# A change to a kernel

A Trainium2 kernel in raw Bass. Each change is traced through the code before it is run; then its result is given, and at the end why.

## The inputs

From the reference program:

~~~python
D_MODEL = 2048
BATCH = 1
SEQ = 256
DEPTH = 4
N_MIXERS = 4
N_SSD = (DEPTH + 3) // 4
N_FOX = (DEPTH + 2) // 4
N_MLA = (DEPTH + 1) // 4
N_S5 = DEPTH // 4
ALPHA = (2.0 * DEPTH) ** 0.25
BETA = (8.0 * DEPTH) ** -0.25
LN_EPS = 1e-5
RMS_EPS = 1e-6
Q_BLOCK = 128
SSD_EXPAND = 2
SSD_D_INNER = SSD_EXPAND * D_MODEL
SSD_HEADDIM = 64
SSD_HEADS = SSD_D_INNER // SSD_HEADDIM
SSD_GROUPS = 8
SSD_STATE = 128
SSD_CONV = 4
SSD_CHUNK = 128
SSD_CONV_DIM = SSD_D_INNER + 2 * SSD_GROUPS * SSD_STATE
SSD_IN_DIM = SSD_D_INNER + SSD_CONV_DIM + SSD_HEADS
DT_PROJ_SCALE = 0.1
FOX_HEADS = 16
FOX_HEAD_DIM = D_MODEL // FOX_HEADS
FOX_WIDTH = FOX_HEADS * FOX_HEAD_DIM
FOX_IN_DIM = 4 * FOX_WIDTH + FOX_HEADS
FGATE_PROJ_SCALE = 0.1
MLA_HEADS = 16
MLA_Q_RANK = 512
MLA_KV_RANK = 512
MLA_NOPE = 128
MLA_ROPE = 64
MLA_V = 128
MLA_WIDTH = MLA_HEADS * MLA_V
MLA_IN_DIM = MLA_Q_RANK + MLA_KV_RANK + MLA_ROPE + MLA_WIDTH
ROPE_BASE = 10000.0
S5_WIDTH = D_MODEL
S5_GROUP = 16
def setup_inputs(seed=0):
    out = dict(first_inputs(seed))
    for name, value in second_inputs(seed + 1).items():
        if name != "x":
            out[name + "_2"] = value
    return out
def setup_inputs(seed=0):
    import zlib
    import numpy as np
    out = dict(_drawn_inputs(seed))
    spreads = {}
    factors = {'ssd_conv_b': 5.59,
     'ssd_norm_w': 8.0,
     'mla_q_norm': 8.0,
     'mla_kv_norm': 8.0,
     's5_lambda_re': 64.0,
     's5_lambda_im': 64.0,
     's5_log_step': 64.0,
     's5_b_re': 64.0,
     's5_b_im': 64.0,
     's5_c_re': 64.0,
     's5_c_im': 64.0,
     's5_d': 6.666,
     's5_w_glu': 2.892,
     's5_b_glu': 8.0,
     'g_mix_2': 3.149,
     'diff_lambda_2': 4.531,
     'diff_subln_2': 5.566,
     'g_cross_2': 8.0,
     'g_mem_2': 8.0,
     'g_ffn_2': 4.094,
     'conv_b_2': 28.654,
     'g_final_2': 7.703}
    for name, (base, spread) in spreads.items():
        noise = np.random.default_rng([zlib.crc32(name.encode()), seed]).standard_normal(out[name].shape)
        drawn = base * np.exp(spread * noise) if base else spread * noise
        out[name] = jnp.asarray(drawn.astype(out[name].dtype))
    for name, factor in factors.items():
        out[name] = (out[name] * factor).astype(out[name].dtype)
    return out
~~~

## The kernel

This version passes the check below. Parts that the changes do not touch are left out, as marked.

~~~python
from contextlib import ExitStack
import numpy as np
import concourse.bass as bass
from concourse import mybir
F32 = mybir.dt.float32
F32R = mybir.dt.float32r
I32 = mybir.dt.int32
ACT = mybir.ActivationFunctionType
ALU = mybir.AluOpType
AX = mybir.AxisListType
P = 128
T = 256
# ... lines 13 to 23 left out
TWO_PI = 2 * np.pi
SSD_GROUPS, SSD_HEADS, SSD_INNER = 8, 64, 4096
E8 = SSD_HEADS // SSD_GROUPS
# ... lines 27 to 32 stand in the diff
CKV_SLOT = S5_SLOT + 64
MIX_SLOT = CKV_SLOT + 8
CROSS_SLOT = MIX_SLOT + 8 * 12
FFN_SLOT = CROSS_SLOT + 8
SLOTS = FFN_SLOT + 11 * 12
def weight_stream(w):
    stream = np.zeros((SLOTS, P, SLOT), np.float32)
    at = [0]
    def put(*pieces):
        column = 0
        for m, r, k, c, n in pieces:
            kc = max(x[2] for x in pieces)
            block = m[r:r + k * P, c:c + n].reshape(k, P, n).transpose(1, 0, 2)
            whole = sum(x[4] for x in pieces)
            view = stream[at[0], :, :kc * whole].reshape(P, kc, whole)
            view[:, :, column:column + n] = block
# ... lines 49 to 56 left out
    def narrow(m):
        stream[at[0]].reshape(P, KC, P)[:, :, :m.shape[1]] = m.reshape(KC, P, -1).transpose(1, 0, 2)
# ... lines 59 to 111 left out
    for lo, hi in ((0, 3), (3, 4)):
# ... lines 113 to 153 left out
C_ID, C_TRI, C_TRIQ, C_ONES = 0, 128, 256, 384
C_MASK = 512
# ... lines 156 to 159 left out
CONSTS = C_NHALF + 64
def shape_constants():
# ... lines 162 to 177 left out
    i = np.arange(512)
    dist = 255 - i
    hot = np.zeros((32, 512), np.float32)
    hot[bucket(np.maximum(dist, 0)), i] = 1
    add = np.zeros((16, 512), np.float32)
    add[:10] = np.where(dist >= 0, 0, NEG)
    count = (dist >= 0) * ((dist <= 128) * 1 + (dist % 4 == 0) * 1 + (dist % 16 == 0) * 1)
    add[10:] = np.where(count > 0, np.log(np.maximum(count, 1)), NEG)
    return c, hot, add
def arrays(w):
    w = {k: np.asarray(v) for k, v in w.items()}
    one = {k: v[0] if v.ndim > 1 and v.shape[0] == 1 else v for k, v in w.items()}
    def cols(m):
        return np.ascontiguousarray(m.reshape(-1, P).T)
    con, hot, add = shape_constants()
    taps = np.concatenate([one["ssd_conv_w"], one["ssd_conv_b"][None]]).reshape(5, 48, P).transpose(2, 0, 1)
    ff = np.concatenate([one["conv_w_2"], one["conv_b_2"][None]]).reshape(4, 44, P).transpose(2, 0, 1)
    return {
        "stream": weight_stream(one),
        "x": one["x"],
        "con": con,
        "ssd_rows": one["ssd_d"][None],
        "ssd_cols": np.stack([one["ssd_dt_bias"], one["ssd_a_log"]], 1),
        "ssd_taps": np.ascontiguousarray(taps),
        "ssd_norm": cols(one["ssd_norm_w"]),
        "gains": np.stack([*one["ln_g"][:3], one["g_mem_2"], one["ln_g"][3], one["g_mix_2"], one["g_cross_2"], one["g_ffn_2"],
# ... lines 204 to 206 left out
        "lat_w": np.concatenate([one["mla_q_norm"], one["mla_kv_norm"]])[None],
        "positions": np.ascontiguousarray(one["positions"].reshape(TT, P).T),
        "s5_par": np.stack([np.ascontiguousarray(x) for x in (
            one["s5_lambda_re"].reshape(64, P).T, one["s5_lambda_im"].reshape(64, P).T,
            np.repeat(one["s5_log_step"][:, None], 64, 1).reshape(64, P).T)], 1),
        "s5_b": np.stack([one[k].reshape(64, P, 16).transpose(1, 0, 2).reshape(P, 1024)
# ... lines 213 to 219 stand in the diff
        "table": np.concatenate([one["rel_bias_table_2"], np.eye(16, dtype=np.float32)]),
        "lambda": one["diff_lambda_2"][None],
        "subln": cols(one["diff_subln_2"]),
        "ff_taps": np.ascontiguousarray(ff),
# ... lines 224 to 236 left out
def wait(engine, sem, at, k=0):
    at = at.plus(k) if isinstance(at, At) else At(at + k)
# ... lines 239 to 241 left out
    elif at.first > 0:
# ... lines 243 to 261 left out
def program(nc, a, keep):
    def sb(name, shape, dt=F32, within=keep):
        return within.enter_context(nc.sbuf_tensor(name, shape, dt))
    def sem(name):
        return keep.enter_context(nc.semaphore(name))
# ... lines 267 to 275 left out
    con = sb("con", [P, CONSTS])
    with ExitStack() as s:
        x5 = sb("x5", [P, 2, 4, 64], within=s)
# ... lines 279 to 285 stand in the diff
    stats = sb("stats", [P, TT, 4, 6])
    mstats = sb("mstats", [P, TT, 4, 6])
    mv = sb("mv", [P, TT, 2])
# ... lines 289 to 292 left out
    ident = con[:, C_ID:C_ID + P]
    tri = con[:, C_TRI:C_TRI + P]
    triq = con[:, C_TRIQ:C_TRIQ + P]
    ones = con[:, C_ONES:C_ONES + P]
    mask = con[:, C_MASK:C_MASK + 384]
    iota = con[:, C_IOTA:C_IOTA + T]
    with ExitStack() as s:
        src = sb("src", [P, TT, D], within=s)
    with ExitStack() as s:
# ... lines 302 to 320 left out
        t1, t2, t3, t4, dtT, dtaT, acsT, eaT = (head_rows[:, i * T:i * T + T] for i in range(8))
# ... lines 322 to 389 left out
    with ExitStack() as s:
        uy5 = sb("uy5", [P, KC + 1, T], within=s)
        z5 = sb("z5", [P, KC, T], within=s)
        bs5 = sb("bs5", [P, 2, 4, 4, 32], within=s)
        cs5 = sb("cs5", [P, 2, 4, 5, 32], within=s)
        wb5 = sb("wb5", [P, 2, 4, P], within=s)
        bg5 = sb("bg5", [P, KC], within=s)
        halfpi = sb("halfpi", [P, 16], within=s)
        pows5 = sb("pows5", [P, 2, 5, 2, 64], within=s)
# ... lines 399 to 405 stand in the diff
        q5 = bs5[:, :, :, :, :].rearrange("p x j s i -> p (x j) (s i)").rearrange("p (k b) t -> p k (b t)", b=2)
        tz5 = cs5[:, :, :, :, :].rearrange("p x j n i -> p (x j n i)")[:, 0:4 * T].rearrange("p (k t) -> p k t", k=4)
# ... lines 408 to 413 stand in the diff
        gc = sb("gc", [P, 4, T], within=s)
        tg = sb("tg", [P, 4, T], within=s)
# ... lines 416 to 418 left out
    banks = keep.enter_context(nc.psum_tensor("banks", [P, 8, N], F32))
    bank = [banks[:, i, :] for i in range(8)]
    pairs = [(bank[0], bank[1]), (bank[2], bank[3])]
# ... lines 422 to 427 stand in the diff
    hi_ready = sem("hi_ready")
    lo_ready = sem("lo_ready")
# ... lines 430 to 510 left out
    s5_loaded = sem("s5_loaded")
# ... lines 512 to 515 left out
    csel_ready = sem("csel_ready")
    bsT_done = sem("bsT_done")
    wb_ready = sem("wb_ready")
# ... lines 519 to 524 stand in the diff
    ring_ready = sem("ring_ready")
    v_done = sem("v_done")
    v_read = sem("v_read")
# ... lines 528 to 581 left out
    def split_high(act, n, early=False):
# ... lines 583 to 586 left out
        at = slice(0, slot_width(n))
        nc.scalar.activation(WH[:, n.first % PARTS, at], raw[:, n.first % RING, at], ACT.Copy).then_inc(hi_ready, 1)
    def split_low(dve, n, early=False):
# ... lines 590 to 592 left out
        at = slice(0, slot_width(n))
        nc.vector.tensor_tensor(WL[:, n.first % RING, at], raw[:, n.first % RING, at],
                                WH[:, n.first % PARTS, at].bitcast(F32), ALU.subtract).then_inc(lo_ready, 1)
# ... lines 596 to 603 left out
        for lo in (0, half):
# ... lines 605 to 608 left out
    def products(pe, n, chunks, width, pair, first, last, xh=XH, xl=XL, k0=0, cols=None, done=True, only=None,
# ... lines 610 to 614 left out
        lo, hi = cols or (0, width)
# ... lines 616 to 649 left out
    def last_products(pe, claims, slot, i, source, chunks=4, begun=(0, 0, 0, 0), turn_second=None, beside=None):
# ... lines 651 to 671 left out
        at = slice(tt * P, tt * P + P)
# ... lines 673 to 677 left out
    def first_products(pe, claims, n, width, pair, i, source, ends=True):
# ... lines 679 to 698 left out
        at = acc[:, tt, c * N:c * N + N]
        ins = nc.vector.tensor_tensor(at, at, bank[c][:, :], ALU.add)
# ... lines 701 to 747 left out
    def turn_high(act, i, lo=0, hi=8):
        for q in range(lo, hi):
# ... lines 750 to 753 left out
            nc.scalar.activation(XH[:, c:c + 4, tt * P:tt * P + P],
                                 bank[4 + q % 4][:, :].rearrange("p (k t) -> p k t", k=4), ACT.Copy).then_inc(xh_ready, 1)
    def turn_low(dve, i, lo=0, hi=8):
        for q in range(lo, hi):
# ... lines 758 to 760 left out
            nc.vector.tensor_tensor(XL[at], bank[4 + q % 4][:, :].rearrange("p (k t) -> p k t", k=4),
                                    XH[at].bitcast(F32), ALU.subtract).then_inc(xl_ready, 1)
# ... lines 763 to 845 left out
    def power(pool, count, lo=0, hi=TT):
# ... lines 847 to 867 left out
    def ssd_tensor(pe, claims):
# ... lines 869 to 897 left out
        def group(g, n, first, last):
# ... lines 899 to 913 left out
            for k in range(6):
                for tt in range(TT):
                    source = natx[:, tt, k * P:k * P + P] if k < 4 else natbc[:, tt, (k - 4) * P:(k - 3) * P]
# ... lines 917 to 925 left out
            nc.tensor.transpose(bank[6][:, 0:P], xc[:, 4, 0:P], ident).then_inc(back_done, 1)
# ... lines 927 to 962 left out
    def ssd_scalar(act):
        def time_steps_one():
# ... lines 965 to 968 left out
            nc.scalar.activation(t3, t2, ACT.Ln, bias=1.0).then_inc(dt_exp, 1)
# ... lines 970 to 974 left out
        def high_out(g):
            wait(act, yt_done, g, 1)
            for k in range(4):
                ins = nc.scalar.activation(YH[:, k, :], bank[6 + k // 2][:, (k % 2) * T:(k % 2) * T + T], ACT.Copy,
                                           scale=nwg(g, k))
            ins.then_inc(yh_ready, 1)
        def high_half(g, tt):
            wait(act, yt_done, g, 1 + tt)
            for k in range(4):
                lo = (k % 2) * T + tt * P
                ins = nc.scalar.activation(YH[:, k, tt * P:tt * P + P], bank[6 + k // 2][:, lo:lo + P], ACT.Copy,
                                           scale=nwg(g, k))
# ... lines 987 to 994 left out
        def group(g, n, first, last):
# ... lines 996 to 1008 left out
            nc.scalar.activation(em[:, :, :, :].rearrange("p c e t -> p (c e t)")[:, 0:6 * T],
                                 xc[:, :, :].rearrange("p k t -> p (k t)"), ACT.Tanh, scale=0.5).then_inc(tanh_ready, 1)
# ... lines 1011 to 1013 left out
            nc.scalar.activation(bnat[:, :], bank[6][:, 0:P], ACT.Copy).then_inc(bnat_ready, 1)
# ... lines 1015 to 1020 left out
            nc.scalar.activation(tz[:, :, :], natz[:, :, :], ACT.Tanh, scale=0.5).then_inc(nat_ready, 1)
# ... lines 1022 to 1029 left out
            nc.scalar.activation(state[:, :], bank[5][:, :], ACT.Copy, scale=0.25).then_inc(state_ready, 1)
# ... lines 1031 to 1070 left out
    def ssd_vector(dve):
        dve.wait_ge(params_loaded, 16 * 5)
        nc.vector.tensor_scalar(hrow[:, :], hrow[:, :], 0.5, None, ALU.mult)
        def time_steps(n):
# ... lines 1075 to 1077 left out
            nc.vector.scalar_tensor_tensor(t2, t1, -1.0, t1, ALU.mult, ALU.max).then_inc(dt_asked, 1)
# ... lines 1079 to 1105 left out
        def heads(x, g, lo=0, n=E8):
# ... lines 1107 to 1170 left out
        def weighted(g, k):
            c, half = k // 2, k % 2
            wait(dve, decay_ready, g.times(4), k + 1)
            nc.vector.tensor_tensor(em[:, c, 4 * half:4 * half + 4, :], decay[:, k % 2, :, :],
                                    cbm[:, c:c + 1, :].to_broadcast([P, 4, P]), ALU.mult).then_inc(m_ready, 1)
        def group(g, n, first, last):
# ... lines 1177 to 1220 left out
            flat = xc[:, :, :].rearrange("p k t -> p (k t)")
            nc.vector.scalar_tensor_tensor(flat, em[:, :, :, :].rearrange("p c e t -> p (c e t)")[:, 0:6 * T], 1.0,
                                           flat, ALU.add, ALU.mult).then_inc(x_silu, 1)
# ... lines 1224 to 1234 left out
            nc.vector.tensor_tensor(cbm[:, :, :], bank[7][:, 0:T].rearrange("p (c t) -> p c t", c=TT),
                                    triq.unsqueeze(1).to_broadcast([P, TT, P]), ALU.mult).then_inc(cb_ready, 1)
# ... lines 1237 to 1333 left out
    SCALE = {"fox": 128.0 ** -0.5, "mla": 192.0 ** -0.5, "diff": 64.0 ** -0.5, "flat": 128.0 ** -0.5}
# ... lines 1335 to 1343 left out
        for j, at in enumerate((0, K_AT[kind])):
# ... lines 1345 to 1386 left out
    def head_to_sbuf(act, m, p, pair, n, kind):
# ... lines 1388 to 1393 left out
        if kind == "fox":
            nc.scalar.activation(tzh[:, p, :, :], nat[:, p, :, 384:512], ACT.Tanh, scale=0.5).then_inc(head_nat, 1)
# ... lines 1396 to 1405 left out
    def head_high(act, m, place, kind):
        wait(act, headT_done, m, 1)
        nc.scalar.activation(YH[:, place, :], bank[7][:, T:2 * T], ACT.Copy,
                             scale=subg[:, 0:1] if kind == "diff" else HEAD_SCALE[kind]).then_inc(headh_ready, 1)
    HEAD_SCALE = {"fox": 0.5, "mla": 0.5, "flat": 1.0}
# ... lines 1411 to 1450 left out
        for q, lo, keys in ((0, 0, P), (1, P, T)):
            nc.vector.tensor_scalar(prob2[:, lo:lo + keys], prob2[:, lo:lo + keys], rsum[:, 1, q:q + 1], None, ALU.mult)
        dve.drain()
        for q, lo, keys in ((0, 0, P), (1, P, T)):
# ... lines 1455 to 1492 left out
    def head_low(dve, m, place, kind):
        wait(dve, headh_ready, m, 1)
        nc.vector.scalar_tensor_tensor(YL[:, place, :], bank[7][:, T:2 * T],
                                       subg[:, 0:1] if kind == "diff" else HEAD_SCALE[kind],
                                       YH[:, place, :].bitcast(F32), ALU.mult, ALU.subtract).then_inc(headl_ready, 1)
    def fox_tensor(pe, claims):
# ... lines 1499 to 1508 left out
        def body(m, n, first):
            o = 0
            for h in range(4):
                pair, p = h % 2, h % 2
                before, two = not (first and h == 0), not (first and h < 2)
# ... lines 1514 to 1544 left out
    def last_heads_tensor(pe, claims, m, kind, slot, i, source, chunks=4, begun=None):
# ... lines 1546 to 1564 left out
    def last_heads_scalar(act, m, kind, slot, i, places=4):
# ... lines 1566 to 1571 left out
    def last_heads_vector(dve, m, kind, slot, i, norm, places=4):
# ... lines 1573 to 1583 left out
    def fox_scalar(act):
# ... lines 1585 to 1590 left out
        def body(m, n, first):
            o = 0
            for h in range(4):
                p = h % 2
                before, two = not (first and h == 0), not (first and h < 2)
# ... lines 1596 to 1614 left out
    def fox_vector(dve):
# ... lines 1616 to 1644 left out
        def body(m, n, first):
            o = 0
            for h in range(4):
                p = h % 2
                before, two = not (first and h == 0), not (first and h < 2)
# ... lines 1650 to 1790 left out
    def mla_scalar(act):
        for j in range(2):
# ... lines 1793 to 1795 left out
            if j == 0:
# ... lines 1797 to 1799 left out
                nc.scalar.activation(cossin[:, 0, :, :], ang[:, :, :], ACT.Sin, scale=0.5).then_inc(act_done, 1)
# ... lines 1801 to 1811 left out
        for j in range(2):
            for tt in range(TT):
                act.wait_ge(lat_done, 2 * j + tt + 1)
                nc.scalar.activation(LH[:, 4 * j:4 * j + 4, tt * P:tt * P + P],
                                     bank[4 + 2 * j + tt][:, :].rearrange("p (k t) -> p k t", k=4),
                                     ACT.Copy).then_inc(lath_ready, 1)
        def first_body(m):
# ... lines 1819 to 1825 left out
            nc.scalar.activation(tz4, z4, ACT.Tanh, scale=0.5).then_inc(nat_ready, 1)
# ... lines 1827 to 1835 left out
        def body(m, n):
# ... lines 1837 to 1853 left out
            nc.scalar.activation(tz4, z4, ACT.Tanh, scale=0.5).then_inc(nat_ready, 1)
# ... lines 1855 to 1866 left out
        nc.scalar.activation(tmp5[:, SINH, :], tmp5[:, THETA, :], ACT.Sin, scale=0.5).then_inc(sines_ready, 1)
# ... lines 1868 to 1882 left out
    def mla_vector(dve):
# ... lines 1884 to 1928 left out
        for j in range(2):
            for tt in range(TT):
                dve.wait_ge(lath_ready, 2 * j + tt + 1)
                at = (slice(None), slice(4 * j, 4 * j + 4), slice(tt * P, tt * P + P))
                nc.vector.tensor_tensor(LL[at], bank[4 + 2 * j + tt][:, :].rearrange("p (k t) -> p k t", k=4),
                                        LH[at].bitcast(F32), ALU.subtract).then_inc(latl_ready, 1)
# ... lines 1935 to 2019 left out
    def whole_turns(dve, x, k):
        nc.vector.tensor_scalar(k, x, 1 / TWO_PI, MAGIC, ALU.mult, ALU.add)
        dve.drain()
        nc.vector.tensor_scalar(k, k, MAGIC, None, ALU.subtract)
# ... lines 2024 to 2026 left out
        dve.drain()
        return nc.vector.tensor_scalar(x, x, PI_SAFE, -PI_SAFE, ALU.min, ALU.max)
# ... lines 2029 to 2035 stand in the diff
        def across(i, ks=range(4)):
            pair, s = BLOCK5[i]
# ... lines 2038 to 2040 left out
                pe.wait_ge(y5l_ready, s + 1)
            products_across(pe, At(S5_SLOT + i), pair, s, ks)
# ... lines 2043 to 2049 stand in the diff
                                              bs5[:, x, j, :, :].rearrange("p s i -> p (s i)"), ident)
            ins.then_inc(bsT_done, 1)
        def inputs_of(c):
            pe.wait_ge(wb_ready, c + 1)
# ... lines 2054 to 2057 left out
                for j in range(4):
                    ins = nc.tensor.matmul(bank[5][:, x * T + j * 64:x * T + j * 64 + 64], wb5[:, x, j, :],
                                           uy5[:, c + 1, j * 64:j * 64 + 64], start=True, stop=True)
# ... lines 2061 to 2075 stand in the diff
                out = bank[7][:, j * 64:j * 64 + 64]
                for x in range(2):
                    nc.tensor.matmul(out, cs5[:, x, j, 1:5, :].rearrange("p n i -> p (n i)"), x5[:, x, j, :],
                                     start=x == 0, stop=False)
                ins = nc.tensor.matmul(out, dt5[:, j, :], uy5[:, c + 1, j * 64:j * 64 + 64], start=False, stop=True)
# ... lines 2081 to 2088 left out
                turn_groups(pe, 3, acc, 6 + i, 7 + i)
        turn_inputs(0)
        for c in range(CHUNKS5):
# ... lines 2092 to 2099 stand in the diff
            outputs_of(c)
            across(i + 1, (2,))
            if c + 1 < CHUNKS5:
# ... lines 2103 to 2130 left out
    def s5_scalar(act):
        n = S5_SLOT
        def trig(c):
            act.wait_ge(turns_loaded[c % 2], 16 * (c // 2 + 1))
            if c:
                act.wait_ge(state_made, c)
            nc.scalar.activation(trig5[:, 1, :], turns5[:, c % 2, :], ACT.Sin, scale=-TWO_PI_SAFE)
            nc.scalar.activation(trig5[:, 0, :], turns5[:, c % 2, :], ACT.Abs)
            act.drain()
            nc.scalar.activation(trig5[:, 0, :], trig5[:, 0, :], ACT.Sin, scale=-TWO_PI_SAFE,
                                 bias=halfpi[:, 0:1]).then_inc(trig_ready, 1)
        def ring(c):
            nc.scalar.activation(ring5[:, :, 1:64], co5[:, R4, 4 * c:4 * c + 4].unsqueeze(2).to_broadcast([P, 4, 63]),
                                 ACT.Copy).then_inc(ring_ready, 1)
        def stack(b, cols, parts):
            lo, hi = cols
            view = banks[:, 2 * (b % 2):2 * (b % 2) + 2, :].rearrange("p b (c k s) -> p (b c) k s", c=2, s=4)
            for i in parts:
                j, t = i // 4, i % 4
                ins = nc.scalar.activation(uy5[32 * (3 - t):32 * (3 - t) + 32, 1 + 4 * b + lo:1 + 4 * b + hi, j * 64:j * 64 + 64],
                                           view[32 * j:32 * j + 32, lo:hi, :, t], ACT.Copy)
            return ins
        def turned_inputs(c):
            act.wait_ge(bsT_done, c + 1)
# ... lines 2155 to 2167 stand in the diff
            for i in parts:
                j, t = i // 4, i % 4
                ins = nc.scalar.activation(view[32 * j:32 * j + 32, :, t],
                                           bank[7][32 * t:32 * t + 32, j * 64:j * 64 + 64], ACT.Copy)
# ... lines 2172 to 2175 left out
        def highs(q):
            nc.scalar.activation(XH[:, 4 * q:4 * q + 4, :], uy5[:, 4 * q:4 * q + 4, :], ACT.Copy).then_inc(y5h_ready, 1)
        def keep_z(b):
            act.wait_ge(slots_used, n + 16 + 4 * b + 4)
            pair = b % 2
# ... lines 2181 to 2186 stand in the diff
        ring(0)
        for i in range(1, 3):
            split_high(act, At(n + 4 + i))
        act.wait_ge(slots_used, n + 4)
        stack(0, (0, 1), range(16))
# ... lines 2192 to 2207 stand in the diff
                stack(0, (2, 3), range(16))
            if c == 1:
                stack(0, (3, 4), range(16)).then_inc(free[0], 1)
# ... lines 2211 to 2222 left out
            if c + 1 < CHUNKS5:
# ... lines 2224 to 2239 left out
        def glu(j, pair, last):
            nc.scalar.activation(tz5[:, :, :], z5[:, 4 * j:4 * j + 4, :], ACT.Tanh, scale=0.5).then_inc(ztanh_ready, 1)
            act.wait_ge(slots_used, n + last + 1)
            view = banks[:, 2 * pair:2 * pair + 2, :].rearrange("p b (c t) -> p (b c) t", t=T)
# ... lines 2244 to 2247 left out
        def high_gated(j, last):
# ... lines 2249 to 2251 left out
            nc.scalar.activation(YH[:, :, :], q5[:, :, :], ACT.Copy).then_inc(o5h_ready, 1)
# ... lines 2253 to 2275 left out
    def s5_vector(dve):
        n = S5_SLOT
        split_low(dve, At(n + 4))
        dve.wait_ge(s5_loaded, 64)
# ... lines 2280 to 2318 stand in the diff
            dve.wait_ge(trig_ready, c + 1)
            cos, sin = (trig5[:, x:x + 1, :].to_broadcast([P, 2, T]) for x in range(2))
            v = bank[5].rearrange("p (x t) -> p x t", x=2)
            nc.vector.tensor_tensor(w5[:, 0:2, :], v, cos, ALU.mult)
            nc.vector.tensor_tensor(w5[:, 2:4, :], v, sin, ALU.mult).then_inc(v_read, 1)
            dve.drain()
            nc.vector.tensor_tensor(w5[:, 0, :], w5[:, 0, :], w5[:, 3, :], ALU.add)
            nc.vector.tensor_tensor(w5[:, 1, :], w5[:, 1, :], w5[:, 2, :], ALU.subtract)
            dve.drain()
            dve.wait_ge(ring_ready, c + 1)
            for x in range(2):
                ins = nc.vector.tensor_tensor_scan(w5[:, 2 + x, :], ring5[:, :, :].rearrange("p j k -> p (j k)"), w5[:, x, :],
                                                   0.0, ALU.mult, ALU.add)
            dve.drain().then_inc(scanned, 1)
            nc.vector.tensor_tensor(q4[:, 0:2, :], w5[:, 2:4, :], cos, ALU.mult)
            nc.vector.tensor_tensor(q4[:, 2:4, :], w5[:, 2:4, :], sin, ALU.mult)
            dve.drain()
            if c:
                dve.wait_ge(y5_done, c)
            one, two, three, four = (q4[:, i, :].rearrange("p (j k) -> p j k", j=4)[:, :, 0:63] for i in range(4))
# ... lines 2339 to 2350 stand in the diff
            nc.vector.tensor_tensor(XL[at], uy5[at], XH[at].bitcast(F32), ALU.subtract).then_inc(y5l_ready, 1)
        input_tables(0)
        split_low(dve, At(n + 5))
        output_tables(0)
        dve.wait_ge(xt_done, 32)
        scale_residual(dve)
        split_low(dve, At(n + 6))
# ... lines 2358 to 2371 stand in the diff
            split_low(dve, At(n + 8 + 2 * c))
            if c + 1 < CHUNKS5:
# ... lines 2374 to 2389 left out
        def low_gated(j):
            dve.wait_ge(o5h_ready, j + 1)
            nc.vector.tensor_tensor(YL[:, :, :], q5[:, :, :], YH[:, :, :].bitcast(F32), ALU.subtract).then_inc(o5l_ready, 1)
        memory_norm = rms_norm(4, memory, memory)
        def add_outs(j, i, swap=0):
            for c in range(4):
# ... lines 2396 to 2399 left out
                elif c == 2:
# ... lines 2401 to 2428 left out
    def s5_powers(pool):
# ... lines 2430 to 2473 left out
        re, im = pows5[:, 0, :, :, :], pows5[:, 1, :, :, :]
# ... lines 2475 to 2479 left out
        lr, li = (x.unsqueeze(1).to_broadcast([P, 2, 64]) for x in (half, sin1))
        t1, t2, t3, t4 = (spare[:, at:at + 128].rearrange("p (a t) -> p a t", a=2) for at in (704, 832, 0, 128))
        for k in range(1, 5):
            nc.gpsimd.tensor_tensor(t1, re[:, k - 1, :, :], lr, ALU.mult)
            nc.gpsimd.tensor_tensor(t2, im[:, k - 1, :, :], li, ALU.mult)
            nc.gpsimd.tensor_tensor(t3, im[:, k - 1, :, :], lr, ALU.mult)
            nc.gpsimd.tensor_tensor(t4, re[:, k - 1, :, :], li, ALU.mult)
            pool.drain()
            nc.gpsimd.tensor_tensor(re[:, k, :, :], t1, t2, ALU.add)
            nc.gpsimd.tensor_tensor(im[:, k, :, :], t3, t4, ALU.subtract)
            pool.drain()
        pool.drain().then_inc(powers_ready, 1)
        for c in range(16):
            nc.gpsimd.tensor_tensor(trig5[:, 0, :].rearrange("p (j k) -> p j k", j=4),
                                    iota[:, 0:64].unsqueeze(1).to_broadcast([P, 4, 64]),
                                    co5[:, TURN4, 4 * c:4 * c + 4].unsqueeze(2).to_broadcast([P, 4, 64]), ALU.mult)
# ... lines 2496 to 2500 left out
            nc.gpsimd.tensor_scalar(trig5[:, 1, :], trig5[:, 1, :], MAGIC, None, ALU.subtract)
            pool.drain()
            nc.gpsimd.tensor_tensor(trig5[:, 1, :], trig5[:, 1, :], trig5[:, 0, :], ALU.subtract)
            pool.drain()
            pool.dma_start(turns_dram[c], trig5[:, 1, :]).then_inc(turns_stored, 16)
    def s5_pool(pool):
        pool.wait_ge(src_ready, 12)
        pool.dma_start(gain[:, :], a["s5_b"]).then_inc(s5_loaded, 16)
        pool.dma_start(offs[:, :], a["s5_c"]).then_inc(s5_loaded, 16)
        pool.wait_ge(turns_stored, 256)
        for c in range(2):
            pool.dma_start(turns5[:, c, :], turns_dram[c]).then_inc(turns_loaded[c], 16)
        low_in_halves(pool, S5_SLOT + 1)
# ... lines 2514 to 2524 stand in the diff
            wait(pe, free[j], claims.claim(j))
        for s in range(4):
# ... lines 2527 to 2531 left out
        for h in range(MEM_HEADS):
            for tt in range(TT):
                ins = nc.tensor.transpose(bank[2 + h // 2][:, (h % 2) * T + tt * P:(h % 2) * T + tt * P + P],
                                          knat[:, tt, h * P:h * P + P], ident)
        ins.then_inc(kT_done, 1)
        turn_groups(pe, 5, src, 0, 4)
    def memory_scalar(act):
# ... lines 2539 to 2549 left out
        for b in range(2):
            ins = nc.scalar.activation(memk[:, 2 * b:2 * b + 2, :].rearrange("p h t -> p (h t)"), bank[2 + b][:, :], ACT.Copy)
# ... lines 2552 to 2574 left out
    def memory_pool(pool):
        rows = a["mem"].rearrange("(t p) d -> p t d", p=P)
        pool.wait_ge(state_made, CHUNKS5)
# ... lines 2578 to 2584 left out
        def store_rows(quarters):
            for q in quarters:
                pool.dma_start(rvec_dram[8 * q:8 * q + 8, :, :].rearrange("p h i -> h p i"),
                               rvec[:, :].unsqueeze(1).to_broadcast([MIX_HEADS, 8, N])).then_inc(rvec_stored, 16)
# ... lines 2589 to 2622 left out
    def mix_tensor(pe, claims):
        def body(m, n, kind, before, first):
            for h in range(2):
# ... lines 2626 to 2629 left out
                one, two = not (first and h == 0), not first
# ... lines 2631 to 2658 left out
        last_heads_tensor(pe, claims, CROSS_HEAD - 1, "flat", CROSS_SLOT - 4, 6, src, 2)
# ... lines 2660 to 2787 left out
    def cross_scalar(act):
# ... lines 2789 to 2794 left out
        nc.scalar.activation(nat[:, 0, 1, :], bank[1][:, :], ACT.Copy).then_inc(free[0], 1)
        act.drain().then_inc(cq_nat, 1)
        for tt in range(TT):
            for b in range(2):
                act.wait_ge(cmax_ready, 2 * tt + b + 1)
                for x in range(2):
                    h = 2 * b + x
                    nc.scalar.activation(cprob[:, h, tt, :], score_bank(tt, b)[:, x * T:x * T + T], ACT.Exp,
                                         scale=SCALE["flat"], bias=cmax[:, h, tt:tt + 1], accum_out=csum[:, h, tt:tt + 1])
                act.drain().then_inc(cprob_ready, 1)
        act.wait_ge(coT_done, 1)
        nc.scalar.activation(YH[:, :, 0:P], column_bank(0).rearrange("p (h t) -> p h t", h=4), ACT.Copy).then_inc(coh_ready, 1)
# ... lines 2807 to 2809 left out
        nc.scalar.activation(YH[:, :, P:T], column_bank(1).rearrange("p (h t) -> p h t", h=4), ACT.Copy).then_inc(coh_ready, 1)
        last_splits(act, CROSS_SLOT + 4, 7, True)
    def cross_vector(dve):
# ... lines 2813 to 2817 left out
        def maxima(tt, b):
# ... lines 2819 to 2823 left out
            nc.vector.tensor_scalar(at, at, SCALE["flat"], None, ALU.mult).then_inc(cmax_ready, 1)
# ... lines 2825 to 2831 left out
        def scaled(tt):
            dve.wait_ge(cpv_done, tt + 1)
            nc.vector.tensor_tensor(nat[:, 0, tt, :].rearrange("p (h n) -> p h n", n=P),
                                    value_bank(tt).rearrange("p (h n) -> p h n", n=P),
                                    csum[:, :, tt:tt + 1].to_broadcast([P, MEM_HEADS, P]), ALU.mult).then_inc(co_nat, 1)
        def low_columns(tt):
            dve.wait_ge(coh_ready, tt + 1)
            at = slice(tt * P, tt * P + P)
            nc.vector.tensor_tensor(YL[:, :, at], column_bank(tt).rearrange("p (h t) -> p h t", h=4),
                                    YH[:, :, at].bitcast(F32), ALU.subtract).then_inc(col_ready, 1)
# ... lines 2842 to 2928 left out
    def ffn_scalar(act):
        def high(i):
            wait(act, hidden_ready, i, 1)
            nc.scalar.activation(YH[:, :, :], hh[:, :, :], ACT.Copy).then_inc(fh_ready, 1)
        def high_half(tt):
            act.wait_ge(hidden_ready, FF_BLOCKS + tt)
            at = slice(tt * P, tt * P + P)
            nc.scalar.activation(YH[:, :, at], hh[:, :, at], ACT.Copy).then_inc(fh_ready, 1)
        def body(i, n, first, last=False):
# ... lines 2938 to 2950 left out
            nc.scalar.activation(tg[:, :, :], gc[:, :, :], ACT.Tanh, scale=0.5).then_inc(gtanh_ready, 1)
# ... lines 2952 to 2954 left out
            if last:
# ... lines 2956 to 2959 left out
                nc.scalar.activation(natu[:, 1, :], bank[3][:, :], ACT.Copy).then_inc(free[1], 1)
# ... lines 2961 to 2972 left out
        nc.scalar.activation(src[:, 1, D // 2:D], src[:, 1, D // 2:D], ACT.Copy, scale=powout[:, 1:2]).then_inc(scaled, 1)
    def ffn_vector(dve):
# ... lines 2975 to 2982 left out
        def low(i):
            wait(dve, fh_ready, i, 1)
            nc.vector.tensor_tensor(YL[:, :, :], hh[:, :, :], YH[:, :, :].bitcast(F32), ALU.subtract).then_inc(fl_ready, 1)
# ... lines 2986 to 2991 left out
        def low_half(tt):
            dve.wait_ge(fh_ready, FF_BLOCKS + tt)
            at = slice(tt * P, tt * P + P)
            nc.vector.tensor_tensor(YL[:, :, at], hh[:, :, at], YH[:, :, at].bitcast(F32), ALU.subtract).then_inc(fl_ready, 1)
# ... lines 2996 to 3067 left out
    def _(sp):
        def load_x(tt):
            sp.dma_start(acc[:, tt, :], a["x"][tt * P:tt * P + P, :]).then_inc(x_loaded[tt], 16)
        def load(n):
# ... lines 3072 to 3074 left out
            source = a["stream"][n.first:n.first + 1] if n.it is None else a["stream"][bass.ds(n.value(), 1)]
            sp.dma_start(raw[:, n.first % RING, 0:width],
                         source[:, :, 0:width].rearrange("s p n -> (s p) n")).then_inc(raw_loaded[n.first % RING], 16)
# ... lines 3078 to 3103 left out
    def _(pool):
        pool.dma_start(ident, a["con"][:, C_ID:C_ID + P]).then_inc(ident_loaded, 16)
        pool.wait_ge(x_loaded[1], 16)
        pool.dma_start(con[:, C_TRI:CONSTS], a["con"][:, C_TRI:CONSTS]).then_inc(params_loaded, 16)
# ... lines 3108 to 3131 left out
        pool.dma_start(d5[:, :], a["s5_d"]).then_inc(s5_loaded, 16)
        pool.dma_start(bg5[:, :], a["s5_bglu"]).then_inc(s5_loaded, 16)
# ... lines 3134 to 3140 left out
        pool.wait_ge(csel_ready, 16)
# ... lines 3142 to 3209 left out
    ins = {f"in_{k}": np.ascontiguousarray(v) for k, v in data.items()}
# ... lines 3211 to 3216 left out
~~~

## The check

Each version is built for the chip and then run in the instruction-level simulator with its race detector on. The run must end, and the outputs must be finite and agree with the reference within bounds. A version can fail by a data race, a semaphore race, a deadlock, NaN or inf, wrong values, a read of memory that it has not written, or a refusal by the build. The simulator fills memory that was never written with NaN and refuses most reads of bytes that still belong to an earlier tile.

## Change 1, to the kernel above

~~~diff
--- before.py
+++ after.py
@@ -27,6 +27,7 @@
 FOX_HEADS = MLA_HEADS = MIX_HEADS = 16
 DFF = 5632
 MEM_HEADS = 4
+CHUNKS5 = 16
 FOX_SLOT = SSD_GROUPS * 16 + 1
 MLA_SLOT = FOX_SLOT + 4 * 20 + 1
 S5_SLOT = MLA_SLOT + 9 + 4 * 12
@@ -213,7 +214,7 @@
                           for k in ("s5_b_re", "s5_b_im")], 1).reshape(P, D),
         "s5_c": np.stack([one[k].transpose(0, 2, 1).reshape(64, P, 16).transpose(1, 0, 2).reshape(P, 1024)
                           for k in ("s5_c_re", "s5_c_im")], 1).reshape(P, D),
-        "s5_d": np.ascontiguousarray(np.tile(one["s5_d"].reshape(64, 32).T, (4, 1))),
+        "s5_d": cols(one["s5_d"]),
         "s5_bglu": cols(one["s5_b_glu"]),
         "mem": one["mem_2"],
         "hot": np.concatenate([hot, add]),
@@ -279,7 +280,8 @@
         ring5 = sb("ring5", [P, 4, 64], within=s)
         dt5 = sb("dt5", [P, 4, P], within=s)
         turns5 = sb("turns5", [P, 2, T], within=s)
-        jump5 = sb("jump5", [P, P], within=s)
+        jump5 = sb("jump5", [P, 32], within=s)
+        dn5 = sb("dn5", [P, P], within=s)
     sb("apart", [P, 24])
     YH = sb("YH", [P, 4, T], F32R)
     YL = sb("YL", [P, 4, T], F32R)
@@ -399,7 +401,7 @@
         w5 = sb("w5", [P, 4, T], within=s)
         trig5 = sb("trig5", [P, 2, T], within=s)
         co5 = sb("co5", [P, 2, 64], within=s)
-        d5 = sb("d5", [P, 64], within=s)
+        d5 = sb("d5", [P, CHUNKS5], within=s)
         spare = small[:, :, :].rearrange("p c n -> p (c n)")
         par5 = spare[:, 0:192].rearrange("p (a t) -> p a t", a=3)
         tmp5 = spare[:, 192:704].rearrange("p (a t) -> p a t", a=8)
@@ -408,6 +410,7 @@
         b5 = gain[:, :].rearrange("p (c t i) -> p c t i", c=2, i=16)
         c5 = offs[:, :].rearrange("p (c t i) -> p c t i", c=2, i=16)
         q4 = small[:, :, :].rearrange("p c n -> p (c n)").rearrange("p (a t) -> p a t", a=4)
+        rows5 = con[:, C_TRI:C_MASK].rearrange("p (k j r i) -> p k j r i", k=2, j=4, r=3)
     with ExitStack() as s:
         natg = sb("natg", [P, TT, N], within=s)
         natu = sb("natu", [P, TT, N], within=s)
@@ -422,6 +425,7 @@
     COPIES = 32
     acs_dram = nc.dram_tensor("acs_scratch", [SSD_HEADS, T], F32, kind="Internal").ap()
     cum_dram = nc.dram_tensor("cum_scratch", [FOX_HEADS, T], F32, kind="Internal").ap()
+    direct_dram = nc.dram_tensor("direct_scratch", [CHUNKS5, P, P], F32, kind="Internal").ap()
     turns_dram = nc.dram_tensor("turns_scratch", [16, P, T], F32, kind="Internal").ap()
     rvec_dram = nc.dram_tensor("rvec_scratch", [COPIES, MIX_HEADS, N], F32, kind="Internal").ap()
     raw_loaded = [sem(f"raw_loaded{i}") for i in range(RING)]
@@ -519,6 +523,8 @@
     direct_done = sem("direct_done")
     direct_copied = sem("direct_copied")
     direct_ready = sem("direct_ready")
+    direct_stored = sem("direct_stored")
+    rows_ready = sem("rows_ready")
     turns_stored = sem("turns_stored")
     turns_loaded = [sem(f"turns_loaded{i}") for i in range(2)]
     trig_ready = sem("trig_ready")
@@ -2029,7 +2035,6 @@
     LRE, LIM, LSTEP = 0, 1, 2
     RADIUS, THETA, SIN1, SINH, CRE, CIM, TMP, TMP2 = range(8)
     TURN4, R4 = 0, 1
-    CHUNKS5 = 16
     BLOCK5 = [((i // 4) % 2, i % 4) for i in range(35)] + [(1, 0), (1, 1), (1, 2), (0, 3), (1, 3)]
     TWO_PI_SAFE = 6.283185
     def s5_tensor(pe, claims):
@@ -2043,7 +2048,7 @@
         def turn_inputs(c):
             pe.wait_ge(bs_ready, c + 1)
             if c:
-                pe.wait_ge(direct_copied, c)
+                pe.wait_ge(wb_ready, c)
             for x in range(2):
                 for j in range(4):
                     ins = nc.tensor.transpose(bank[4 + 2 * x][:, j * P:j * P + P],
@@ -2061,15 +2066,17 @@
             ins.then_inc(v_done, 1)
         def direct_of(c):
             pe.wait_ge(csel_ready, c + 1)
-            for j in range(4):
-                for x in range(2):
-                    ins = nc.tensor.matmul(bank[4][0:32, j * P:j * P + P], bs5[:, x, j, 0, :],
+            if c:
+                pe.wait_ge(direct_copied, c)
+            for x in range(2):
+                for j in range(4):
+                    ins = nc.tensor.matmul(bank[7][32 * j:32 * j + 32, T:T + P], bs5[:, x, j, 0, :],
                                            cs5[:, x, j, 0:4, :].rearrange("p n i -> p (n i)"),
                                            start=x == 0, stop=x == 1)
             ins.then_inc(direct_done, 1)
         def outputs_of(c):
             pe.wait_ge(state_made, c + 1)
-            pe.wait_ge(direct_ready, c + 1)
+            pe.wait_ge(direct_ready, 16 * 4 * (c + 1))
             if c:
                 pe.wait_ge(y5_read, c)
             for j in range(4):
@@ -2092,8 +2099,8 @@
             i = 4 + 2 * c
             if c == 0:
                 across(i)
+            direct_of(c)
             inputs_of(c)
-            direct_of(c)
             if c:
                 across(i)
             across(i + 1, (0, 1))
@@ -2155,13 +2162,15 @@
             for x in range(2):
                 ins = nc.scalar.activation(wb5[:, x, :, :].rearrange("p j i -> p (j i)"), bank[4 + 2 * x][:, :], ACT.Copy)
             ins.then_inc(wb_ready, 1)
-        def direct(c):
-            act.wait_ge(direct_done, c + 1)
-            view = bank[4][0:32, :].rearrange("p (j w) -> p j w", j=4)
-            for q in range(4):
-                at = slice(32 * q, 32 * q + 32)
-                ins = nc.scalar.activation(dt5[at, :, 32 * (3 - q):P], view[:, :, 0:32 * (q + 1)], ACT.Copy)
-            ins.then_inc(direct_copied, 1)
+        def rows_of_chunk(c):
+            four = slice(4 * c, 4 * c + 4)
+            if c:
+                act.wait_ge(csel_ready, c)
+            for kind, (source, one, two) in enumerate(((c5, 1, 0), (b5, 0, 1))):
+                nc.scalar.activation(rows5[:, kind, :, 0, :], source[:, one, four, :], ACT.Copy)
+                nc.scalar.activation(rows5[:, kind, :, 1, :], source[:, two, four, :], ACT.Copy)
+                ins = nc.scalar.activation(rows5[:, kind, :, 2, :], source[:, one, four, :], ACT.Copy, scale=-1.0)
+            ins.then_inc(rows_ready, 1)
         def unstack(c, parts):
             act.wait_ge(y5_done, c + 1)
             view = uy5[:, c, :].rearrange("p (k s) -> p k s", s=4)
@@ -2181,6 +2190,8 @@
             nc.scalar.activation(z5[:, 4 * b:4 * b + 4, :].rearrange("p c t -> p (c t)"),
                                  banks[:, 2 * pair:2 * pair + 2, :].rearrange("p b n -> p (b n)"),
                                  ACT.Copy).then_inc(free[pair], 1)
+        act.wait_ge(s5_loaded, 64)
+        rows_of_chunk(0)
         split_high(act, At(n + 4))
         trig(0)
         act.wait_ge(zeroed, 2)
@@ -2192,16 +2203,14 @@
         act.drain().then_inc(u4_ready, 1)
         turned_inputs(0)
         stack(0, (1, 2), range(16))
-        direct(0)
         for c in range(CHUNKS5):
             if c == 14:
                 act.wait_ge(slots_used, n + 32)
                 for q in range(3):
                     highs(q)
-            if c:
-                direct(c)
             split_high(act, At(n + 7 + 2 * c))
             if c + 1 < CHUNKS5:
+                rows_of_chunk(c + 1)
                 trig(c + 1)
                 ring(c + 1)
             if c == 0:
@@ -2280,39 +2289,33 @@
         dve.wait_ge(zeroed, 2)
         dve.wait_ge(powers_ready, 1)
         flat = q4.rearrange("p a t -> p (a t)")
-        def select(target, source, kind, powers, c):
+        def select(target, kind, powers, t1, t2, c):
             four = slice(4 * c, 4 * c + 4)
-            shape = [P, 4, powers, 16]
+            shape = [P, 4, powers, 32]
             re, im = (pows5[:, x, 0:powers, kind, four].rearrange("p n j -> p j n").unsqueeze(3).to_broadcast(shape)
                       for x in range(2))
-            s_re, s_im = (source[:, x, four, :].unsqueeze(2).to_broadcast(shape) for x in range(2))
-            size = 4 * powers * 16
-            t1, t2 = (flat[:, i * size:i * size + size].rearrange("p (j n i) -> p j n i", j=4, i=16) for i in range(2))
-            one, two = (re, im) if kind else (im, re)
-            for x in range(2):
-                nc.vector.tensor_tensor(t1, s_re, (re, im)[x], ALU.mult)
-                nc.vector.tensor_tensor(t2, s_im, (im, re)[x], ALU.mult)
-                dve.drain()
-                for h in range(2):
-                    at = slice(64 * h, 64 * h + 64)
-                    out = target[at, x, :, :, 16 * h:16 * h + 16]
-                    if x == 0:
-                        ins = nc.vector.tensor_tensor(out, t1[at], t2[at], ALU.add)
-                    elif kind == 0:
-                        ins = nc.vector.tensor_tensor(out, t1[at], t2[at], ALU.subtract)
-                    else:
-                        ins = nc.vector.tensor_tensor(out, t2[at], t1[at], ALU.subtract)
-                dve.drain()
-            return ins
+            lo, hi = (rows5[:, kind, :, r:r + 2, :].rearrange("p j r i -> p j (r i)").unsqueeze(2).to_broadcast(shape)
+                      for r in range(2))
+            size = 4 * powers * 32
+            t1, t2 = (t[:, 0:size].rearrange("p (j n i) -> p j n i", j=4, i=32) for t in (t1, t2))
+            nc.vector.tensor_tensor(t1, lo, re if kind else im, ALU.mult)
+            nc.vector.tensor_tensor(t2, hi, im if kind else re, ALU.mult)
+            dve.drain()
+            for h in range(2):
+                at = slice(64 * h, 64 * h + 64)
+                out = target[at, :, :, 0:powers, 16 * h:16 * h + 16].rearrange("p x j n i -> p (j n) x i")
+                nc.vector.tensor_tensor(out, t1[at].rearrange("p j n (x i) -> p (j n) x i", x=2),
+                                        t2[at].rearrange("p j n (x i) -> p (j n) x i", x=2), ALU.add)
         def input_tables(c):
+            dve.wait_ge(rows_ready, c + 1)
             if c:
                 dve.wait_ge(direct_done, c)
-            select(bs5, b5, 1, 4, c)
+            select(bs5, 1, 4, flat, flat[:, 512:1024], c)
             dve.drain().then_inc(bs_ready, 1)
         def output_tables(c):
             if c:
                 dve.wait_ge(y5_done, c)
-            select(cs5, c5, 0, 5, c)
+            select(cs5, 0, 5, flat, w5[:, :, :].rearrange("p a t -> p (a t)"), c)
             dve.drain().then_inc(csel_ready, 1)
         def scan(c):
             dve.wait_ge(v_done, c + 1)
@@ -2339,12 +2342,13 @@
             nc.vector.tensor_tensor(x5[:, 0, :, 1:64], one, four, ALU.subtract)
             nc.vector.tensor_tensor(x5[:, 1, :, 1:64], two, three, ALU.add)
             dve.drain().then_inc(state_made, 1)
-        def skip(c):
-            dve.wait_ge(direct_copied, c + 1)
-            for j in range(4):
-                ins = nc.vector.scalar_tensor_tensor(dt5[:, j, :], jump5[:, :], d5[:, 4 * c + j:4 * c + j + 1], dt5[:, j, :],
-                                                     ALU.mult, ALU.add)
-            ins.then_inc(direct_ready, 1)
+        def direct(c):
+            dve.wait_ge(direct_done, c + 1)
+            if c:
+                dve.wait_ge(direct_stored, 16 * c)
+            nc.vector.scalar_tensor_tensor(dn5[:, 0:32], jump5[:, :], d5[:, c:c + 1], bank[7][:, T:T + 32], ALU.mult, ALU.add)
+            nc.vector.tensor_copy(dn5[:, 32:P], bank[7][:, T + 32:T + P])
+            dve.drain().then_inc(direct_copied, 1)
         def lows(q):
             dve.wait_ge(y5h_ready, q + 1)
             at = (slice(None), slice(4 * q, 4 * q + 4), slice(None))
@@ -2358,14 +2362,14 @@
         nc.vector.tensor_scalar(bg5[:, :], bg5[:, :], 0.5, None, ALU.mult)
         for q in range(4):
             at = slice(32 * q, 32 * q + 32)
-            nc.vector.tensor_copy(jump5[at, 32 * (3 - q):32 * (3 - q) + 32], ident[at, 32 * q:32 * q + 32])
+            nc.vector.tensor_copy(jump5[at, :], ident[at, 32 * q:32 * q + 32])
         dve.drain()
         for c in range(CHUNKS5):
             if c == 14:
                 for q in range(3):
                     lows(q)
+            direct(c)
             scan(c)
-            skip(c)
             split_low(dve, At(n + 7 + 2 * c))
             if c + 1 < CHUNKS5:
                 input_tables(c + 1)
@@ -2514,11 +2518,19 @@
         nc.gpsimd.memset(dt5[:, :, :].rearrange("p j i -> p (j i)"), 0.0)
         nc.gpsimd.memset(x5[:, :, :, :].rearrange("p x j k -> p (x j k)"), 0.0)
         nc.gpsimd.memset(ring5[:, :, :].rearrange("p j k -> p (j k)"), 0.0)
-        nc.gpsimd.memset(jump5[:, :], 0.0)
         pool.drain().then_inc(zeroed, 1)
-        for c in range(2, CHUNKS5):
-            pool.wait_ge(trig_ready, c - 1)
-            pool.dma_start(turns5[:, c % 2, :], turns_dram[c]).then_inc(turns_loaded[c % 2], 16)
+        def place_direct(c):
+            pool.wait_ge(direct_copied, c + 1)
+            pool.dma_start(direct_dram[c], dn5[:, :]).then_inc(direct_stored, 16)
+            pool.wait_ge(direct_stored, 16 * (c + 1))
+            for q in range(4):
+                pool.dma_start(dt5[32 * q:32 * q + 32, :, 32 * (3 - q):P],
+                               direct_dram[c].rearrange("(j i) w -> i j w", j=4)[:, :, 0:32 * (q + 1)]).then_inc(direct_ready, 16)
+        for c in range(CHUNKS5):
+            if c >= 2:
+                pool.wait_ge(trig_ready, c - 1)
+                pool.dma_start(turns5[:, c % 2, :], turns_dram[c]).then_inc(turns_loaded[c % 2], 16)
+            place_direct(c)
     POWERS_BEFORE_MIX = SSD_GROUPS + 1 + 2 * 3 + 1 + 2 * 3
     def memory_tensor(pe, claims):
         for j in range(2):
~~~

### Trace

1. The hunks, in order.
 - `CHUNKS5 = 16` moves to module level.
 - `s5_d` becomes `cols(...)`, so `d5` is [P,16].
 - `jump5` is [P,32]; new `dn5` is [P,P].
 - `rows5` is a view of `con` columns 128:512.
 - New DRAM `direct_dram` [16,P,P]; new semaphores `direct_stored`, `rows_ready`.
 - PE: `turn_inputs` waits on `wb_ready`. `direct_of` writes bank 7 columns 256:384 in four quadrants and moves ahead of `inputs_of`. `outputs_of` waits for 64(c+1).
 - ACT: `direct` goes; `rows_of_chunk` comes.
 - DVE: `select` is rewritten with scratch in `flat` and `w5`. `skip` becomes `direct(c)`, ahead of `scan(c)`.
 - Pool: the `jump5` memset goes; `place_direct` stores once and loads four times per chunk.

2. Space. The early stack held x5 512, ring5 256, dt5 512, turns5 512, jump5 128 = 1920 floats. It now holds 512+256+512+512+32+128 = 1952. What follows in its place is apart 24 + YH 1024 + YL 1024 = 2072 floats, so `dn5` still lies over YL. `d5` shrinks by 48 floats. `dn5` is first written after `direct_done` 1, by which time PE has finished every earlier matmul that read YL. The YL writes visible in this phase (`low_gated`) belong to the gated stage after the chunks.

3. `rows5`: 2·4·3·16 = 384 = 512−128, exact. It destroys `tri`, `triq` and `ones`; `mask` and `iota` start at or beyond 512. The printed use of `triq` is in SSD. Uses of `ones` or `tri` after S5, if any, are in omitted lines.

4. Algebra of `select`. Kind 0: rows are [im, re, −im] of c5. `lo*im` = [s_im·im, s_re·im]; `hi*re` = [s_re·re, −s_im·re]. The sums are s_re·re+s_im·im and s_re·im−s_im·re, the old results. Kind 1: rows are [re, im, −re] of b5, giving s_re·re+s_im·im and s_im·re−s_re·im, which is the old t2−t1. Signs agree.

5. Shapes. Input size is 4·4·32 = 512, in `flat[0:512]` and `flat[512:1024]`. Output size is 640, in `flat` and in w5's 1024. `(j n)` merges in bs5 (4 of 4 powers) and cs5 (5 of 5). Each add has partition + 3 dims, and both inputs start at partition 0 or 64 together. A drain separates products from adds, and a drain follows before the increment.

6. Does w5 as scratch clash? `scan` ends with `dve.drain().then_inc(state_made, 1)` and w5 has no other printed user. Its first write moves up from `scan(0)` to `output_tables(0)`, after `zeroed` 2 and `powers_ready`. cs5 and bs5 in the same stack are written at that time already. The earlier tenants of exactly those bytes are not printed.

7. `rows_of_chunk(c)` overwrites rows of c−1. The wait `csel_ready, c` covers `output_tables(c-1)`, and `input_tables(c-1)` precedes it on DVE for the first chunk, as `input_tables(0)` and `output_tables(0)` show; later calls to `output_tables` are omitted. DVE then waits `rows_ready, c + 1`. ACT waits `s5_loaded, 64`: four DMAs (d5, bg5, b, c). The reload of gain sits behind `csel_ready, 16`, which implies `rows_ready` 16. Reads of b5 and c5 are safe.

8. The skip term. Old: partition i, t=4c+j, value s5_d[128c+32j+i]. New: `d5[32j+i, c]` = s5_d[128c+32j+i]. `jump5[32q+i, i]` = 1 and every byte of [P,32] is written, so the memset is not missed. The term lands in columns 0:32, where the old shift 32(3−q) began.

9. Placement. `direct_dram[c]` row 32j+i goes to `dt5[32q+i, j, 32(3-q):P]`, width 32(q+1), as the old ACT copy did. The remaining triangle keeps the pool memset, drained before the loop.

10. DMA order. Chunk 0: the store takes `direct_stored` to 16, Pool waits 16, then four loads take `direct_ready` to 64. Chunk 7: 128 and 512. Chunk 15: 256 and 1024. The Trainium skill warns that DMAs in flight sharing a semaphore can satisfy a partial count. Here the wait is for the full total, and the next chunk's loads need `direct_copied` c+2, behind PE's `outputs_of(c)`. So counts cannot mix. DVE waits `direct_stored, 16 * c` before rewriting dn5.

11. dt5 overwritten while PE reads it? Loads for c follow `direct_copied` c+1, which follows `direct_done` c+1. PE issues `direct_of(c)` after `outputs_of(c-1)`, and matmuls complete in program order. Closed.

12. Cycle hunt. Middle trip c=7: PE `direct_of(7)` needs csel 8 (DVE trip 6) and direct_copied 7. DVE `direct(7)` needs that. Pool's place 7 follows, then turns 8 (which needs trig_ready 7). ACT `trig(8)` waits for turns 8 and state_made 8. DVE `scan(7)` needs v_done 8, from wb_ready 8, made by `turned_inputs(7)`. Nothing returns to `trig(8)`. Trip 0: `rows_of_chunk(1)` needs csel 1, made before DVE's loop. Trip 14: `highs` need slots_used n+32 from PE trip 13; DVE's `lows` precede `direct(14)` and only await ACT. Trip 15 has no successor tables. No cycle in the printed lines.

13. Accumulation in bank 7. Order is x outer, j inner: start on quadrants 0, 1, 2, 3, then four adds. The zero region is bank × written quadrant, so no group clears another. Completed y sums in columns 0:256 lose bits, not data, and the next `outputs_of` starts afresh. M=32 at 0/32/64/96 is a legal column position. `direct(c)` has one PSUM input per DVE instruction.

14. Bank 7 across engines. `unstack(c-1)` on ACT reads columns 0:256. `direct_of(c)` waits only csel c+1 and direct_copied c; `y5_read` is awaited later, in `outputs_of(c)`. DVE's `direct(c)` read may also overlap that ACT read. The bytes are disjoint (256:384 against 0:256), so there is no byte race, but the bank and quadrants are the same, which the Trainium skill calls a collision when simultaneous. `output_tables(c)` starts only after y5_done c and runs two 640-element products plus two adds, while `unstack` is up to sixteen small copies from the same moment. The printed lines give no semaphore edge; the calls to `unstack` and neighbouring lines are omitted. This stays open as a possible bank conflict.

15. `turn_inputs(c)` on banks 4 and 6: their only reader is now `turned_inputs(c-1)`, and `pe.wait_ge(wb_ready, c)` covers it. bs5 rewriting waits `direct_done, c`, after PE's transposes of the same chunk.

16. Weighing. Algebra, counts, aliasing and dt5 reuse close. The riskiest new access is `bank[7][32 * j:32 * j + 32, T:T + P]` beside `unstack`. Its bytes are disjoint and the csel/y5_done chain delays it, but it has no printed bank-level order. Next is the loss of `ones`. A pass is the likelier forecast, with a bank conflict as the main alternative.

Verdict before the run: it passes the check (chance of passing: 62 in 100).

### Result

The version failed with a data race.

~~~text
PsumBankConflict: PSUM bank conflict (core 0): PE WRITE(banks) and the earlier Activation READ(banks) both use PSUM bank 7, partitions 0-31, and nothing orders them: the earlier instruction is Activation instruction #760 and engine PE is only synchronized with Activation instructions through #755.
Prior Instruction I-3104 : ACT Activation out=[dt.float32@uy5_set+139264:[[4352, 32], [4, 64]]] in=[dt.float32@banks_set+3648:[[4096, 32], [1, 64]], 0, 1, 0] func=ActivationFunctionType.Copy 
Current Instruction I-17337 :  PE Matmult wait:S[direct_copied]>=1 out=[dt.float32@banks_set+3840:[[4096, 32], [1, 128]]] in=[dt.float32@cs5_set:[[1280, 128], [1, 128]], dt.float32@bs5_set:[[1024, 128], [1, 32]]] start_tensor_calc=True stop_tensor_calc=False tile_size=(128, 32) tile_position=(0, 0) 
~~~

## Trying a fix

Step 14 already found this fault. The current instruction, PE `direct_copied` >= 1, is `direct_of(1)` at 3840 = 7·512 + 256. The earlier Activation #760 at 3648 = 7·512 + 64 is `unstack(0)`; PE is synchronized only through #755. A repair can free the direct product, and its reader `direct(c)`, of bank 7. Bank 4 serves after `inputs_of(c)`; an earlier `y5_read` wait might deadlock on unprinted `unstack` calls.

~~~diff
--- before.py
+++ after.py
@@ -2050,4 +2050,5 @@
             if c:
                 pe.wait_ge(wb_ready, c)
+                pe.wait_ge(direct_copied, c)
             for x in range(2):
                 for j in range(4):
@@ -2071,5 +2072,5 @@
             for x in range(2):
                 for j in range(4):
-                    ins = nc.tensor.matmul(bank[7][32 * j:32 * j + 32, T:T + P], bs5[:, x, j, 0, :],
+                    ins = nc.tensor.matmul(bank[4][32 * j:32 * j + 32, 0:P], bs5[:, x, j, 0, :],
                                            cs5[:, x, j, 0:4, :].rearrange("p n i -> p (n i)"),
                                            start=x == 0, stop=x == 1)
@@ -2100,6 +2101,6 @@
             if c == 0:
                 across(i)
+            inputs_of(c)
             direct_of(c)
-            inputs_of(c)
             if c:
                 across(i)
@@ -2347,6 +2348,6 @@
             if c:
                 dve.wait_ge(direct_stored, 16 * c)
-            nc.vector.scalar_tensor_tensor(dn5[:, 0:32], jump5[:, :], d5[:, c:c + 1], bank[7][:, T:T + 32], ALU.mult, ALU.add)
-            nc.vector.tensor_copy(dn5[:, 32:P], bank[7][:, T + 32:T + P])
+            nc.vector.scalar_tensor_tensor(dn5[:, 0:32], jump5[:, :], d5[:, c:c + 1], bank[4][:, 0:32], ALU.mult, ALU.add)
+            nc.vector.tensor_copy(dn5[:, 32:P], bank[4][:, 32:P])
             dve.drain().then_inc(direct_copied, 1)
         def lows(q):
~~~

`inputs_of(c)` waits `wb_ready` c+1, so ACT has finished with bank 4 before `direct_of(c)` writes it; DVE follows through `direct_done`, and the next `turn_inputs` waits `direct_copied`. Bank 7 keeps only the outputs, guarded by `y5_read`. No semaphore total changes, and `direct(c)` precedes the tables that `turn_inputs` already awaits, so no cycle arises. The remaining risk is a hidden second fault: an unprinted use of `ones` or `tri`, or earlier tenants of the new scratch bytes. Chance of passing: 77 in 100.

The patched version passed the check.

The pass confirms that the bank 7 pair was the fault and that bank 4 has room and order for the product; the patched version was not run on a chip. The patch cures it. It gives up the move of `direct_of(c)` ahead of `inputs_of(c)`, and its `direct(c)` hunk also removes the DVE read of bank 7 beside `unstack`. That an earlier `y5_read` wait "might deadlock" is a guess at left-out lines, and no run tested it.

## Why change 1 failed

The deciding rule, from the message and the Trainium skill's PSUM page, goes by bank and quadrant: disjoint columns give no protection. `output_tables(c)` and `unstack(c-1)` both start from `y5_done`, so `csel_ready` does not order the second before `direct_of(c)`. Before the change the product lay in `bank[4]`, issued after the `wb_ready` wait of `inputs_of(c)`, and bank 7 was written only behind `y5_read`.

On a chip (not run), an actual overlap would raise `PSUM_COLLISION` and could corrupt the ACT read. Nothing excludes one; how often it would happen is unknown.

The trace in hindsight. Step 14 had the right place: "The printed lines give no semaphore edge". It left the matter open, and step 16 forecast a pass partly because "the csel/y5_done chain delays it". A delay is not an order. The position of `pe.wait_ge(y5_read, c)`, after `direct_of(c)` in the PE stream, showed this before the run. The comparison of instruction lengths could not settle a check of ordering.

Step 14's other pair, DVE's `direct(c)` read beside `unstack`, had no printed order either in the failing version; the patched version reads `bank[4]` there. Step 15 holds for the failing version; in the patched one bank 4 has a second reader, DVE's `direct(c-1)`. The `bs_ready` wait of `turn_inputs(c)` already orders that read, because `direct(c-1)` drains on DVE before `input_tables(c)`, so the added `direct_copied` wait only states the order. The overwritten `ones`, also kept as a risk in step 16, is no fault under this check: the patched version keeps `rows5` and passes. Step 13 is right about bits and column positions, but those rules do not order engines. The other recounted numbers, 1952 floats, 512 and 640 elements, and 64 and 1024 on `direct_ready`, hold.

To carry over. When a matmul output moves into unused columns of a PSUM bank, list every other engine's access to that bank and quadrant and require that semaphores, directly or through a chain, order each of them before or after the new write. For an access that must come first, a wait placed later in the PE stream, or a likely delay, does not count.
